# A change to a kernel

A Trainium2 kernel in raw Bass. Each change is traced through the code before it is run; then its result is given, and at the end why.

## The inputs

From the reference program:

~~~python
D_MODEL = 1024
BATCH = 1
SEQ = 512
DEPTH = 2
N_EVEN = (DEPTH + 1) // 2
N_ODD = DEPTH // 2
HG_HEADS = 4
HG_DK = 128
HG_DV = 128
HG_WIDTH = HG_HEADS * HG_DK
HG_CHUNK = 32
CV_CH = D_MODEL - HG_HEADS * HG_DV
CV_K = 31
IN_COLS = 4 * HG_WIDTH + 2 * CV_CH
POOL_WINDOWS = (2, 4, 8, 16)
POOL_GROUPS = len(POOL_WINDOWS)
POOL_CH = D_MODEL // POOL_GROUPS
MEM_LEN = 256
XA_HEADS = 4
XA_DH = D_MODEL // XA_HEADS
D_FF = -(-(8 * D_MODEL) // (3 * 256)) * 256
ALPHA = (2 * DEPTH) ** 0.25
BETA = (8 * DEPTH) ** -0.25
LN_EPS = 1e-5
RMS_EPS = 1e-6
N_A_LAYERS = DEPTH // 2
N_B_LAYERS = DEPTH - N_A_LAYERS
GLA_HEADS = 4
GLA_KEY_DIM = D_MODEL // 2
GLA_VAL_DIM = D_MODEL
GLA_HK = GLA_KEY_DIM // GLA_HEADS
GLA_HV = GLA_VAL_DIM // GLA_HEADS
GLA_GATE_RANK = 16
GLA_GATE_NORM = 16.0
GLA_CHUNK = 64
A_PROJ = 2 * GLA_KEY_DIM + 2 * GLA_VAL_DIM + GLA_GATE_RANK
SWA_HEAD_DIM = 64
SWA_Q_HEADS = D_MODEL // SWA_HEAD_DIM
SWA_GROUP = 8
SWA_KV_HEADS = SWA_Q_HEADS // SWA_GROUP
def setup_inputs(seed=0):
    out = dict(first_inputs(seed))
    for name, value in second_inputs(seed + 1).items():
        if name != "x":
            out[name + "_2"] = value
    return out
def setup_inputs(seed=0):
    import zlib
    import numpy as np
    out = dict(_drawn_inputs(seed))
    spreads = {}
    factors = {'lb_param': 4.502,
     'mem_ln_g': 8.0,
     'mem_ln_b': 3.469,
     'hg_norm_g': 8.0,
     'cv_b': 5.804,
     'cv_ln_g': 8.0,
     'cv_ln_b': 8.0,
     'pool_scale': 6.3,
     'a_onorm_2': 4.872,
     'kv_norm_2': 8.0,
     'b_sinks_2': 35.172,
     'ln_mlp_2': 3.784,
     'ln_final_2': 7.449}
    for name, (base, spread) in spreads.items():
        noise = np.random.default_rng([zlib.crc32(name.encode()), seed]).standard_normal(out[name].shape)
        drawn = base * np.exp(spread * noise) if base else spread * noise
        out[name] = __import__('jax').numpy.asarray(drawn.astype(out[name].dtype))
    for name, factor in factors.items():
        out[name] = (out[name] * factor).astype(out[name].dtype)
    return out
~~~

## The kernel

This version passes the check below. Parts that the changes do not touch are left out, as marked.

~~~python
import math
from contextlib import ExitStack
import numpy as np
import concourse.bass as bass
from concourse import mybir
F32 = mybir.dt.float32
F32R = mybir.dt.float32r
U32 = mybir.dt.uint32
ACT = mybir.ActivationFunctionType
ALU = mybir.AluOpType
AX = mybir.AxisListType
D, T, P = 1024, 512, 128
KT = D // P
TT = T // P
MEM = 256
MT = MEM // P
# ... lines 17 to 20 left out
HEADS = 4
# ... lines 22 to 31 left out
UNITS = {}
N_UNITS = 0
for _name, _n in STAGES:
    UNITS[_name] = N_UNITS
# ... lines 36 to 82 left out
FILL = {}
def side(n):
    return (n + (n > UNITS["skv"])) % 2
def plan_banks():
    used, full = [0] * 8, [0] * 8
    def fill(key, bank, unit=None):
        FILL[key] = (bank, used[bank], 0, unit, full[bank] + 1, 0)
        used[bank] += 1
        full[bank] += unit is None
# ... lines 92 to 95 left out
        for key, b, unit in fills:
# ... lines 97 to 102 left out
    def pair(stage, j):
        n = UNITS[stage] + j
        fill((stage, j, 0), 2 * side(n))
        fill((stage, j, 1), 2 * side(n) + 1, n)
# ... lines 107 to 117 left out
    def gla():
        for h in range(HEADS + 1):
# ... lines 120 to 122 left out
            for head in (0, 1) if h == 0 else (h + 1,):
                if head < HEADS:
                    fill(("gla", "scores", head), 4)
                    fill(("gla", "kend", head), 5)
            if h < HEADS:
                fill(("gla", "o", h, 0), 6)
# ... lines 129 to 152 stand in the diff
                step(j - 2)
            pair(stage, j)
        for s in range(2, steps):
# ... lines 156 to 204 left out
            c += k + 1
        for f in downs(name, "last", c):
            fill(*f)
# ... lines 208 to 214 stand in the diff
            pairs("mixo", 4)
        else:
            def pool_values(g):
# ... lines 218 to 269 left out
SUMMED = 2
POOL_TILES = 4 * KT
HG_FILLER = [("mk0", j) for j in range(4)] + [("mv0", j) for j in range(4)]
# ... lines 273 to 281 left out
        self.eng, self.sem, self.n, self.i, self.per = eng, sem, 0, None, 0
    def step(self, ins):
        ins.then_inc(self.sem, 1)
        self.n += 1
        return self.n
    def wait(self, n=None):
        self.eng.wait_ge(self.sem, at(self.i, self.per, self.n if n is None else n))
# ... lines 289 to 297 left out
    def next(self, name, k=1):
        self.n[name] = self.n.get(name, 0) + k
        self.eng.wait_ge(self.sems[name], self.n[name])
    def skip(self, name, k):
        self.n[name] = self.n.get(name, 0) + k
SIGNALS = [
    "first_hi", "first_lo",
    "x_hi",
    "tile_ready",
# ... lines 307 to 330 left out
def build(nc, x, mem, params, consts, table, w_gk2, sinks, w, out):
    scratch = nc.dram_tensor("rel_scratch", [16, P, 384], F32, kind="Internal").ap()
    with ExitStack() as ctx:
        def sb(stack, name, shape, dt=F32):
            return stack.enter_context(nc.sbuf_tensor(name, shape, dt))
        def new_sem(name):
            return ctx.enter_context(nc.semaphore(name))
        sem = {n: new_sem(n) for n in SIGNALS}
# ... lines 339 to 352 left out
        ident = sb(ctx, "ident", [P, P])
        ones = sb(ctx, "ones", [P, P])
# ... lines 355 to 362 left out
        rsum = sb(ctx, "rsum", [P, 2, TT])
        rsnk = sb(ctx, "rsnk", [P, 2, TT])
        rinv = sb(ctx, "rinv", [P, 2, TT])
        hdec = sb(ctx, "hdec", [P, 2, 16])
        hmask = gmask = sb(ctx, "mask", [P, P])
        nskb = sb(ctx, "nskb", [P, 16])
        eps = sb(ctx, "eps", [P, 1])
# ... lines 370 to 376 left out
        kend_hg = sb(alias, "kend_hg", [P, KT, T])[:, KT // 2:, :]
# ... lines 378 to 381 left out
        sum_x = sb(ctx, "sum_x", [P, T])
        sum_q = sb(ctx, "sum_q", [P, T])
        sq = sb(ctx, "sq", [P, 2, T])
        vh1 = sb(alias, "vh1", [P, D], F32R)
        alias.close()
        mean = sb(ctx, "mean", [P, T])
        rstd = sb(ctx, "rstd", [P, T])
# ... lines 389 to 391 left out
        mk = sb(first, "mk", [P, KT, MEM])
        vl0 = sb(alias, "vl0", [P, MT * D], F32R)
        alias.close()
        mv = sb(first, "mv", [P, MT * D])
        mixer = ExitStack()
        hb = sb(mixer, "hb", [P, HEADS, T])
        hk = sb(mixer, "hk", [P, HEADS, T])
        hq = sb(mixer, "hq", [P, HEADS, T])
# ... lines 400 to 406 stand in the diff
        mixer.close()
        mk1 = sb(first, "mk1", [P, KT, MEM])
        vl1 = sb(alias, "vl1", [P, MT * D], F32R)
# ... lines 410 to 468 left out
        bias = sb(swa_mem, "bias", [P, 16, 2 * P])
# ... lines 470 to 478 left out
        def bank(key):
            return banks[FILL[key][0]]
        def wait_full(eng, key, i=None):
            b, _, _, unit, n, per = FILL[key]
            if unit is None:
                eng.wait_ge(bank_full[b], at(i, per, n))
            else:
                eng.wait_ge(unit_used, at(i, per, unit + 1))
        def wait_free(eng, key, i=None):
            b, n, per = FILL[key][:3]
            if n:
                eng.wait_ge(bank_free[b], at(i, per, n))
        def wait_drained(eng, key, i=None):
            b, n, per = FILL[key][:3]
            eng.wait_ge(bank_free[b], at(i, per, n + 1))
        def free(ins, key):
            ins.then_inc(bank_free[FILL[key][0]], 1)
        def col(name, k=0):
            c = COL[name] + k
            return prm[:, c:c + 1]
        LN_TAIL = {"mixn0": "mix", "mixn1": "mix", "xan0": "xa", "xan1": "xa", "ffnn0": "ffn", "ffnn1": "ffn"}
        def pair_keys(stage, n=4):
# ... lines 501 to 573 left out
        def _(pe):
            seen = Seen(pe, sem)
            def mm(dst, a, b, start, stop):
                return pe.matmul(dst, a, b, start=start, stop=stop)
# ... lines 578 to 581 left out
            def full(ins, key):
                b, _, _, unit, _, _ = FILL[key]
                ins.then_inc(bank_full[b] if unit is None else unit_used, 1)
# ... lines 585 to 589 left out
                seen.next("tile_ready")
# ... lines 591 to 693 left out
            def mem_src(k):
                return memh[:, k, :], meml[:, k, :]
            def filler(stage):
                for j in range(2):
                    if stage[:2] == "mk":
# ... lines 699 to 787 stand in the diff
                    wait_free(pe, ("gla", "scores", h))
                    for t in range(TT):
                        a = slice(t * P, (t + 1) * P)
                        last = mm(bank(("gla", "scores", h))[:, a], gk[:, h, a], gq[:, h, a], True, True)
                    full(last, ("gla", "scores", h))
                    wait_free(pe, ("gla", "kend", h))
# ... lines 794 to 797 left out
                def within_chunks(h, half):
                    key = ("gla", "o", h, half)
                    wait_free(pe, key)
                    for s in range(2):
                        t = 2 * half + s
                        mm(bank(key)[:, s * 2 * P:(s + 1) * 2 * P], sum_x[:, t * P:(t + 1) * P],
                           gv[:, t, h * 2 * P:(h + 1) * 2 * P], s == 0, False)
                def state_steps(h, t):
                    for c in range(2):
                        if 2 * t + c == 2 * TT - 1:
                            continue
                        key = ("gla", "ds", h, 2 * t + c)
                        wait_free(pe, key)
                        r = slice(64 * c, 64 * c + 64)
                        full(mm(bank(key)[:, 0:2 * P], kT[r, t * P:(t + 1) * P],
                                gv[r, t, h * 2 * P:(h + 1) * 2 * P], True, True), key)
                def across_chunks(h, t):
                    key = ("gla", "o", h, t // 2)
                    for c in range(2):
# ... lines 817 to 819 left out
                        wait_drained(pe, ("gla", "ds", h, i - 1))
# ... lines 821 to 824 left out
                def feature_major(h):
                    for half in range(2):
                        wait_drained(pe, ("gla", "o", h, half))
                    for d in range(2):
                        key = ("gla", "oT", h, d)
                        wait_free(pe, key)
                        for t in range(TT):
                            last = pe.transpose(bank(key)[:, t * P:(t + 1) * P], osc[:, t, d * P:(d + 1) * P], ident[:, :])
                        full(last, key)
# ... lines 834 to 981 left out
            feature_unit("q", 1)
            token_half("v", 0, 0, xtile, TT)
            token_half("v", 0, 1, xtile, TT)
# ... lines 985 to 991 stand in the diff
                    pe.wait_ge(w_lo_ready, c + 1)
                    for m in range(2):
                        wait_free(pe, ("mixo", j, m))
                for k in tiles:
                    if ready:
                        ready(k)
                    for m in range(2):
                        last = mm3(bank(("mixo", j, m))[:, :], weights(c, k * 256 + m * P, P), xtile(k), k == 0, k == KT - 1)
# ... lines 1000 to 1005 stand in the diff
            mixed(0, range(4, KT), tile_ready)
            mixed(1, range(4, KT))
            feature_unit("mixo", 2)
# ... lines 1009 to 1145 left out
                    half_unit("sq", 1 + it // 4, it // 2 % 2, range(4 * (it % 2), 4 * (it % 2) + 4), ytile)
# ... lines 1147 to 1194 left out
            feature_unit("sq", 0, ytile, ready=tile_and_sums("r2"))
# ... lines 1196 to 1212 left out
        def _(act):
            seen = Seen(act, sem)
            steps = Tally(act, act_steps)
            def give(ins, name):
                ins.then_inc(sem[name], 1)
# ... lines 1218 to 1230 left out
            def drain(key, dst, src, func=ACT.Copy, i=None, **kw):
                wait_full(act, key, i)
                free(act.activation(dst, src, func, **kw), key)
            def drain_pair(stage, j, dst, n=T, func=ACT.Copy, **kw):
                for m in range(2):
                    drain((stage, j, m), dst(m), bank((stage, j, m))[:, 0:n], func, **kw)
# ... lines 1237 to 1240 left out
            def high(k, src, scale=None, dst=None):
                kw = {} if scale is None else {"scale": scale}
                give(act.activation((xh if dst is None else dst)[:, k, :], src, ACT.Copy, **kw), "x_hi")
# ... lines 1244 to 1247 left out
            def root_mean_square(key, n):
                wait_full(act, key)
                free(act.activation(rstd[:, :], bank(key)[:, :], ACT.Ln, scale=1.0 / n, bias=eps[:, :]), key)
                wait_drained(act, key)
                give(act.activation(rstd[:, :], rstd[:, :], ACT.Exp, scale=-0.5), "rstd_ready")
# ... lines 1253 to 1320 left out
            def chunks(name, final_squares=True):
# ... lines 1322 to 1326 left out
                def up(tag, c, chunk, i=None):
                    if not (gate and tag == "first"):
                        split_hi(c + 1, i, per)
                    if gate:
                        for m in range(2):
                            key = (name, tag, "g", m)
                            drain(key, sil[:, m, :], bank(key)[:, :], ACT.Silu, i)
                        split_hi(c + 2, i, per)
                    for m in range(2):
# ... lines 1336 to 1338 left out
                        else:
                            act.wait_ge(sem["hf_ready"], at(i, 4, 2 * (base - 2 * FFN_CHUNKS + chunk) + m + 1))
# ... lines 1341 to 1362 left out
                for k in range(KT):
                    wait_drained(act, (name, "last", "d", k))
                    if name == "mlp0":
                        high(k, xs[:, k, :], col("kvn", k))
                    else:
# ... lines 1368 to 1437 stand in the diff
                    if h == 0:
                        seen.next("b_ready", HEADS)
                    if h:
                        seen.next("kq_ready")
                        wait_full(act, ("gla", "kend", h - 1))
                    give(act.activation(geb[:, :], gb[:, h, :], ACT.Exp, scale=1.0 / 16.0), "eb_ready")
                    give(act.activation(genb[:, :], gb[:, h, :], ACT.Exp, scale=-1.0 / 16.0), "eb_ready")
                def scaled_rows(h, half):
# ... lines 1446 to 1448 left out
                    for s in range(2):
                        t = 2 * half + s
                        last = act.activation(osq[:, s, :], bank(key)[:, s * 2 * P:(s + 1) * 2 * P], ACT.Square,
                                              accum_out=rsum[:, h % 2, t:t + 1])
                    steps.step(last)
                    steps.wait()
                    steps.step(act.activation(r, rsum[:, h % 2, 2 * half:2 * half + 2], ACT.Ln, scale=1.0 / (2 * P), bias=eps[:, :]))
                    steps.wait()
                    steps.step(act.activation(r, r, ACT.Exp, scale=-0.5))
                    steps.wait()
# ... lines 1459 to 1463 left out
                def outputs(h):
                    for d in range(2):
                        wait_drained(act, ("gla", "oT", h, d))
                        high(2 * h + d, mh[:, h % 2, d, :])
                prepare(0)
                last_values()
                for h in range(HEADS):
                    drain(("gla", "kend", h), kT[:, :], bank(("gla", "kend", h))[:, :])
# ... lines 1472 to 1487 left out
            def cross_attention(l):
                name = f"xa{l}"
                def step(h):
# ... lines 1491 to 1499 left out
                    if h < HEADS:
                        seen.next("rowmax_ready")
                        for t in range(TT):
                            key = (name, "s", h, t // 2)
                            last = act.activation(pr[:, h % 2, t, :], bank(key)[:, (t % 2) * MEM:(t % 2 + 1) * MEM], ACT.Exp,
                                                  bias=rmax[:, h % 2, t:t + 1], accum_out=rsum[:, h % 2, t:t + 1])
# ... lines 1506 to 1523 left out
            act.activation(w_hi[:, 0, UNIT // 2:], w_raw[:, 0, UNIT // 2:], ACT.Copy).then_inc(w_hi_ready, 1)
            for k in range(4, KT):
                if k % 2 == 0:
                    act.wait_ge(x_loaded[k // 2 + 1], 16)
# ... lines 1528 to 1534 stand in the diff
            split_hi(U + 2)
            split_hi(U + 3)
            drain_pair("ag1", 0, lambda m: cacc[:, 2 + m, :], func=ACT.Sigmoid)
# ... lines 1538 to 1556 left out
            drain_pair("q", 0, lambda m: hq[:, m, :])
# ... lines 1558 to 1562 left out
            steps.wait()
            give(act.activation(memh[:, :, :].rearrange("p k t -> p (k t)"), mk[:, :, :].rearrange("p k t -> p (k t)"), ACT.Copy), "memn_ready")
            drain_pair("q", 1, lambda m: hq[:, 2 + m, :])
# ... lines 1566 to 1568 left out
            def values_out():
                for t in range(TT):
                    drain(("v", 0, t), hv[:, t, :], bank(("v", 0, t))[:, :])
            split_hi(UNITS["v"] + 1)
            split_hi(UNITS["v"] + 2)
            def conv_squares():
# ... lines 1575 to 1582 stand in the diff
                steps.step(act.activation(cacc[:, k, :], cacc[:, k, :], ACT.Silu, scale=col("cv_g", k), bias=col("cv_lb", k)))
                steps.wait()
                high(4 + k, cacc[:, k, :])
            act.preload_act_table_set("natural_log_exp_and_others")
            residual(pair_keys("mixo"), UNITS["mixo"], 4, None, first=1)
            for l in range(2):
# ... lines 1589 to 1591 left out
                queries_ahead(lambda j: j and split_hi(UNITS[f"xq{l}"] + j + 1),
                              lambda j: drain_pair(f"xq{l}", j, lambda m: qf[:, 2 * j + m, :], scale=0.0625),
# ... lines 1594 to 1600 left out
                if l == 0:
                    n = UNITS[FILLER["ffnn0"]] + 2
                    seen.skip("tile_ready", POOL_TILES)
                    def values_out(g):
                        for half in range(2):
                            key = ("pool", "z", g, half)
                            drain(key, zt[:, g, 2 * half:2 * half + 2, :],
                                  bank(key)[:, :].rearrange("p (t n) -> p t n", t=2))
                    def scaled(k):
                        seen.next("tile_ready")
# ... lines 1611 to 1725 left out
        def _(dve):
# ... lines 1727 to 1729 left out
            def give(ins, name):
                ins.then_inc(sem[name], 1)
                made[name] = made.get(name, 0) + 1
# ... lines 1733 to 1749 left out
            def rest(k, src, gain=None, hi=None, lo=None):
                h, l = (xh if hi is None else hi)[:, k, :].bitcast(F32), (xl if lo is None else lo)[:, k, :]
                seen.next("x_hi")
                if gain is None:
                    return dve.tensor_tensor(l, src, h, ALU.subtract)
                return dve.scalar_tensor_tensor(l, src, gain, h, ALU.mult, ALU.subtract)
# ... lines 1756 to 1766 left out
            def add_to_sums(k, has_mean, x_at, tiles=KT, late=SUMMED):
                if k == 0 or k >= tiles - late:
                    return
                if has_mean:
                    add_to_sum_x(k, x_at)
                add_to_sum_q(k, tiles, late)
# ... lines 1773 to 1796 left out
                            give(rest(k, xs[:, k, :], col(gain, k), yh, yl), "tile_ready")
                        sums_behind(k, keys, has_mean, 0 if gain else 1)
                    for k in () if not gain or j == n_units - 1 else (2 * j, 2 * j + 1):
                        give(rest(k, xs[:, k, :], col(gain, k), yh, yl), "tile_ready")
# ... lines 1801 to 1860 left out
                give(rest(k, xs[:, k, :]), "tile_ready")
# ... lines 1862 to 1932 left out
            def conv_taps(pair):
                done = [0, 0]
                for j in range(TAPS):
                    for m in range(2):
# ... lines 1937 to 1939 left out
                        if j == 0:
                            ins = dve.tensor_scalar(a, u, wj, col("cv_b", ct), ALU.mult, ALU.add)
                        else:
                            dve.wait_ge(dve_steps, done[m])
                            ins = dve.scalar_tensor_tensor(a, u, wj, a, ALU.mult, ALU.add)
# ... lines 1945 to 1949 left out
            conv = {"it": iter(())}
            def taps(n):
# ... lines 1952 to 2051 stand in the diff
                def prepare(h):
                    dec = hdec[:, h % 2, 0:8]
                    seen.next("eb_ready", 2)
# ... lines 2055 to 2057 left out
                    steps.wait()
# ... lines 2059 to 2061 left out
                def state_steps(h, t):
                    for c in range(2):
# ... lines 2064 to 2067 left out
                        src = bank(key)[:, 0:2 * P]
                        to = gs[:, ((i + 1) % 8) * 2 * P:((i + 1) % 8 + 1) * 2 * P]
# ... lines 2070 to 2072 left out
                        else:
                            wait_drained(dve, ("gla", "ds", h, i - 1))
# ... lines 2075 to 2082 left out
                def outputs(h):
                    for d in range(2):
                        give(rest(2 * h + d, mh[:, h % 2, d, :]), "tile_ready")
                def masked_scores(h):
                    key = ("gla", "scores", h)
                    wait_full(dve, key)
                    free(dve.copy_predicated(sum_x[:, :].rearrange("p (t s) -> p t s", t=TT),
                                             gmask[:, :].bitcast(U32).unsqueeze(1).broadcast_to([P, TT, P]),
                                             bank(key)[:, :].rearrange("p (t s) -> p t s", t=TT)), key)
# ... lines 2092 to 2110 left out
            def cross_attention(l):
                name = f"xa{l}"
                def step(h, unit=None):
# ... lines 2114 to 2131 left out
                    if h < HEADS:
# ... lines 2133 to 2138 left out
                        steps.wait()
# ... lines 2140 to 2154 left out
                give(rest(k, xs[:, k, :]), "tile_ready")
# ... lines 2156 to 2158 left out
                give(rest(k, xs[:, k, :]), "tile_ready")
            dve.wait_ge(w_hi_ready, 1)
            first_rest(slice(UNIT // 2, UNIT)).then_inc(w_lo_ready, 1)
            for k in range(4, KT):
                give(rest(k, xs[:, k, :]), "tile_ready")
# ... lines 2164 to 2166 left out
            steps.wait()
            steps.step(dve.tensor_tensor(lbm[:, :], lbm[:, :], lbp[:, 2, :], ALU.max))
            steps.wait()
# ... lines 2170 to 2172 left out
            steps.wait()
            steps.step(dve.tensor_tensor(lbm[:, :], lbm[:, :], lbs[:, 2, :], ALU.add))
            steps.wait()
            steps.step(dve.reciprocal(lbm[:, :], lbm[:, :]))
            steps.wait()
            steps.step(dve.tensor_tensor(lb0[:, :], lbs[:, 0, :], lbm[:, :], ALU.mult))
# ... lines 2179 to 2185 stand in the diff
                    wait_full(dve, key)
                    wait_drained(dve, (gates, 0, m))
# ... lines 2188 to 2190 left out
            def memory_sums():
# ... lines 2192 to 2195 left out
                steps.wait()
# ... lines 2197 to 2200 left out
                steps.wait()
# ... lines 2202 to 2235 left out
            steps.wait()
# ... lines 2237 to 2250 left out
                wait_drained(dve, ("q", j, 1))
            dve.wait_ge(hmask_loaded, 16)
            def clear_kpad():
# ... lines 2254 to 2261 stand in the diff
            residual(pair_keys("mixo"), UNITS["mixo"], 4, True, ALPHA, first=1)
            for l in range(2):
                stage = FILLER[f"mixn{l}"]
# ... lines 2265 to 2488 left out
~~~

## The check

Each version is built for the chip and then run in the instruction-level simulator with its race detector on. The run must end, and the outputs must be finite and agree with the reference within bounds. A version can fail by a data race, a semaphore race, a deadlock, NaN or inf, wrong values, a read of memory that it has not written, or a refusal by the build. The simulator fills memory that was never written with NaN and refuses most reads of bytes that still belong to an earlier tile. The race detector takes semaphore waits and drains, with what follows from them, as order. Queue order serves between TensorE's matmuls and transposes, except in the row-tile case below; on another engine it does not order a compute instruction's write after an earlier compute instruction's read, whatever the distance. It also counts as data races, when nothing orders them, two engines on one PSUM bank and 32-partition quadrant, reads included; two matmuls from different row tiles of one tiling mode into one bank and quadrant; and two Pool instructions in which different Q7 cores both read or both write the same 16 partitions, the cores being counted from each operand's start partition. A wait on an engine's compute instruction covers its earlier compute instructions. Most reads of SBUF or PSUM bytes last written under another tensor's name are refused, padding included.

## Change 1, to the kernel above

~~~diff
--- before.py
+++ after.py
@@ -129,24 +129,28 @@
                 fill(("gla", "o", h, 1), 7)
                 for i in range(2 * TT - 1):
                     fill(("gla", "ds", h, i), i % 4)
-    def linear_attention(name, filler):
+    def recurrence():
         for h in range(HEADS):
-            fill((name, "scores", h), 4)
-            fill((name, "kend", h), 5)
-            if filler and filler[2 * h][0] == "mk0":
-                pair(*filler[2 * h])
-            elif filler:
+            if h == 0:
+                fill(("hg", "scores", 0), 4)
+                fill(("hg", "kend", 0), 5)
+            fill(("hg", "o", h), 6 + h % 2)
+            fill(("hg", "ds", h, 0), 4)
+            fill(("hg", "ds", h, 1), 5)
+            if h < 2:
+                pair("mk0", 2 * h)
+            else:
                 token_pair("mv0", h - 2, MT)
             if h:
-                fill((name, "ssq", h - 1), 6 + (h - 1) % 2)
-            fill((name, "o", h, 0), 6 + h % 2)
-            fill((name, "ds", h, 0), 4)
-            fill((name, "ds", h, 1), 5)
-            if filler and filler[2 * h + 1][0] == "mk0":
-                pair(*filler[2 * h + 1])
-            fill((name, "ds", h, 2), 4)
-            fill((name, "ds", h, 3), 5)
-        fill((name, "ssq", HEADS - 1), 6 + (HEADS - 1) % 2)
+                fill(("hg", "oT", h - 1), 6 + (h - 1) % 2)
+            fill(("hg", "ds", h, 2), 4)
+            fill(("hg", "ds", h, 3), 5)
+            if h < 2:
+                pair("mk0", 2 * h + 1)
+            if h + 1 < HEADS:
+                fill(("hg", "scores", h + 1), 4)
+                fill(("hg", "kend", h + 1), 5)
+        fill(("hg", "oT", HEADS - 1), 4)
     def queries_ahead(stage, step, steps):
         for j in range(4):
             if j >= 2:
@@ -208,7 +212,7 @@
     pairs("ag0", 1), pairs("a0", 1), pairs("ag1", 1), pairs("f", 2)
     norm("memn")
     pairs("g", 2), pairs("a1", 1), pairs("q", 2), token_pair("v", 0, TT)
-    linear_attention("hg", HG_FILLER)
+    recurrence()
     norm("cvn")
     for l in range(2):
         if l == 0:
@@ -400,7 +404,7 @@
         hv = sb(mixer, "hv", [P, TT, HEADS * P])
         hg = sb(mixer, "hg", [P, HEADS, T])
         cacc = sb(mixer, "cacc", [P, 4, T])
-        hs = sb(mixer, "hs", [P, 8 * P])
+        hs = sb(mixer, "hs", [P, 15 * P])
         heb = sb(mixer, "heb", [P, T])
         henb = sb(mixer, "henb", [P, T])
         cu = sb(mixer, "cu", [P, 2, TAPS - 1 + T])
@@ -699,89 +703,73 @@
                         feature_unit(stage, j, mem_src, MEM)
                     else:
                         token_half(stage, 0, j, mem_src, MT)
-            def linear_attention(name, chunk, q, k, states, kend, kpad, v_at, dv, filler):
-                cpt = P // chunk
-                slots = 8
-                w_ = dv * P
+            def recurrence():
                 def unit(j):
-                    if filler:
-                        stage, jj = filler[j]
-                        if stage == "mk0":
-                            feature_unit(stage, jj, mem_src, MEM)
-                        else:
-                            token_half(stage, jj // 2, jj % 2, mem_src, MT)
-                def square_sum(h):
-                    key = (name, "ssq", h)
-                    seen.next("osq_ready")
-                    wait_free(pe, key)
-                    for d in range(dv):
-                        last = mm(bank(key)[:, :], ones[:, :], sq[:, 1 - d, :], d == 0, d == dv - 1)
-                    full(last, key)
+                    stage, jj = HG_FILLER[j]
+                    if stage == "mk0":
+                        feature_unit(stage, jj, mem_src, MEM)
+                    else:
+                        token_half(stage, jj // 2, jj % 2, mem_src, MT)
                 def open_head(h):
                     seen.next("kq_ready")
-                    wait_free(pe, (name, "scores", h))
+                    wait_free(pe, ("hg", "scores", h))
                     for t in range(TT):
                         a = slice(t * P, (t + 1) * P)
-                        last = mm(bank((name, "scores", h))[:, a], k[:, h, a], q[:, h, a], True, True)
-                    full(last, (name, "scores", h))
-                    wait_free(pe, (name, "kend", h))
+                        last = mm(bank(("hg", "scores", h))[:, a], hk[:, h, a], hq[:, h, a], True, True)
+                    full(last, ("hg", "scores", h))
+                    wait_free(pe, ("hg", "kend", h))
                     for t in range(TT):
                         a = slice(t * P, (t + 1) * P)
-                        last = pe.transpose(bank((name, "kend", h))[:, a], kend[:, a], ident[:, :])
-                    full(last, (name, "kend", h))
+                        last = pe.transpose(bank(("hg", "kend", h))[:, a], henb[:, a], ident[:, :])
+                    full(last, ("hg", "kend", h))
+                def within_chunks(h):
+                    wait_drained(pe, ("hg", "scores", h))
+                    wait_free(pe, ("hg", "o", h))
+                    for t in range(TT):
+                        a = slice(t * P, (t + 1) * P)
+                        mm(bank(("hg", "o", h))[:, a], sum_x[:, a], hv[:, t, h * P:(h + 1) * P], t == 0, False)
+                def state_steps(h, t):
+                    key = ("hg", "ds", h, t)
+                    wait_free(pe, key)
+                    for c in range(4 if t < TT - 1 else 3):
+                        last = mm(bank(key)[:, c * P:(c + 1) * P], kend_hg[:, t, c * P:(c + 1) * P],
+                                  hv[:, t, h * P:(h + 1) * P], True, True)
+                    full(last, key)
+                def across_chunks(h):
+                    key = ("hg", "o", h)
+                    for t in range(TT):
+                        wait_drained(pe, ("hg", "ds", h, t))
+                        for c in range(4):
+                            i = 4 * t + c
+                            if i == 0:
+                                continue
+                            last = mm(bank(key)[32 * c:32 * c + 32, t * P:(t + 1) * P], hq[:, h, i * 32:(i + 1) * 32],
+                                      hs[:, (i - 1) * P:i * P], False, t == TT - 1)
+                    full(last, key)
+                def feature_major(h):
+                    key = ("hg", "oT", h)
+                    wait_drained(pe, ("hg", "o", h))
+                    wait_free(pe, key)
+                    for t in range(TT):
+                        a = slice(t * P, (t + 1) * P)
+                        last = pe.transpose(bank(key)[:, a], rstd[:, a], ident[:, :])
+                    full(last, key)
+                open_head(0)
                 for h in range(HEADS):
-                    open_head(h)
+                    within_chunks(h)
+                    wait_drained(pe, ("hg", "kend", h))
+                    state_steps(h, 0)
+                    state_steps(h, 1)
                     unit(2 * h)
                     if h:
-                        square_sum(h - 1)
-                    wait_drained(pe, (name, "scores", h))
-                    for d in range(dv):
-                        wait_free(pe, (name, "o", h, d))
-                        for t in range(TT):
-                            a = slice(t * P, (t + 1) * P)
-                            mm(bank((name, "o", h, d))[:, a], v_at(t, h * w_ + d * P, P), sum_x[:, a], t == 0, False)
-                    wait_drained(pe, (name, "kend", h))
-                    def state_steps(t):
-                        key = (name, "ds", h, t)
-                        wait_free(pe, key)
-                        for c in range(cpt):
-                            if t * cpt + c == T // chunk - 1:
-                                break
-                            last = mm(bank(key)[:, c * w_:(c + 1) * w_], kpad[:, t, c * P:(c + 1) * P],
-                                      v_at(t, h * w_, w_), True, True)
-                        full(last, key)
-                    def across_chunks(t):
-                        wait_drained(pe, (name, "ds", h, t))
-                        for c in range(t * cpt, (t + 1) * cpt):
-                            if c == 0:
-                                continue
-                            a = slice(c * chunk, (c + 1) * chunk)
-                            for d in range(dv):
-                                s = (c % slots) * w_ + d * P
-                                end = c == T // chunk - 1
-                                last = mm(bank((name, "o", h, d))[:, a], states[:, s:s + P], q[:, h, a], False, end)
-                                if end:
-                                    full(last, (name, "o", h, d))
-                        if t == 1 and filler:
-                            last.then_inc(sem["inter_done"], 1)
-                    if filler:
-                        state_steps(0)
-                        state_steps(1)
-                        unit(2 * h + 1)
-                        across_chunks(0)
-                        state_steps(2)
-                        across_chunks(1)
-                        state_steps(3)
-                    else:
-                        for t in range(TT):
-                            state_steps(t)
-                        across_chunks(0)
-                        across_chunks(1)
-                    across_chunks(2)
-                    across_chunks(3)
-                if filler:
-                    square_sum(HEADS - 1)
-                return square_sum
+                        feature_major(h - 1)
+                    state_steps(h, 2)
+                    state_steps(h, 3)
+                    unit(2 * h + 1)
+                    if h + 1 < HEADS:
+                        open_head(h + 1)
+                    across_chunks(h)
+                return feature_major
             def gated_attention():
                 def open_head(h):
                     seen.next("kq_ready")
@@ -985,7 +973,7 @@
             pe.wait_ge(ident_loaded, 16)
             seen.next("mem_ready")
             wait_drained(pe, ("v", 0, 3))
-            linear_attention("hg", 32, hq, hk, hs, henb, kend_hg, lambda t, c, n: hv[:, t, c:c + n], 1, HG_FILLER)
+            last_of_mixer = recurrence()
             def mixed(j, tiles, ready=None):
                 c = UNITS["mixo"] + j
                 if tiles[0] == 0:
@@ -1000,6 +988,7 @@
                         if k == KT - 1:
                             full(last, ("mixo", j, m))
             mixed(0, range(0, 3), tile_ready)
+            last_of_mixer(HEADS - 1)
             layer_norm_sums("cvn", lambda k: cacc[:, k, :], lambda k: pe.wait_ge(sem["conv_ready"], k + 1), 4, all_tiles=True)
             mixed(0, range(3, 4), tile_ready)
             mixed(1, range(0, 4))
@@ -1368,70 +1357,71 @@
                         square(k, xs[:, k, :])
                         if name == "ffn1" and k == KT - 2:
                             split_hi(UNITS["gq"])
-            def linear_attention(name, chunk, b_, eb, kend, kpad, scale, dv, out_tile, filler, last_values, before_last=None):
+            def recurrence():
                 def prepare(h):
                     if h == 0:
                         seen.next("b_ready", HEADS)
                     if h:
                         seen.next("kq_ready")
-                        wait_full(act, (name, "kend", h - 1))
-                    give(act.activation(eb[:, :], b_[:, h, :], ACT.Exp, scale=scale), "eb_ready")
-                    give(act.activation(kend[:, :], b_[:, h, :], ACT.Exp, scale=-scale), "eb_ready")
+                        wait_full(act, ("hg", "kend", h - 1))
+                    give(act.activation(heb[:, :], hb[:, h, :], ACT.Exp), "eb_ready")
+                    give(act.activation(henb[:, :], hb[:, h, :], ACT.Exp, scale=-1.0), "eb_ready")
                 def unit(j):
-                    if filler:
-                        stage, jj = filler[j]
-                        c = UNITS[stage] + jj
-                        split_hi(c + 1)
-                        if stage == "mk0":
-                            drain_pair(stage, jj, lambda m: mk[:, 2 * jj + m, :], MEM)
-                        else:
-                            for t in range(MT * (jj % 2)):
-                                f = t * D + jj // 2 * T
-                                drain((stage, jj // 2, t), mv[:, f:f + T], bank((stage, jj // 2, t))[:, :])
-                def finish(h):
-                    root_mean_square((name, "ssq", h), dv * P)
-                def outputs(h):
-                    for d in range(dv):
-                        seen.next("y_ready")
-                        high(dv * h + d, out_tile(h, d))
-                prepare(0)
-                last_values()
-                seen.next("kpad_ready")
-                for h in range(HEADS):
-                    key = (name, "kend", h)
+                    stage, jj = HG_FILLER[j]
+                    c = UNITS[stage] + jj
+                    split_hi(c + 1)
+                    if stage == "mk0":
+                        drain_pair(stage, jj, lambda m: mk[:, 2 * jj + m, :], MEM)
+                    else:
+                        for t in range(MT * (jj % 2)):
+                            f = t * D + jj // 2 * T
+                            drain((stage, jj // 2, t), mv[:, f:f + T], bank((stage, jj // 2, t))[:, :])
+                def padded_keys(h):
+                    key = ("hg", "kend", h)
                     wait_full(act, key)
-                    for c in range(P // chunk):
-                        r = slice(c * chunk, (c + 1) * chunk)
-                        last = act.activation(kpad[r, :, c * P:(c + 1) * P],
+                    for c in range(4):
+                        r = slice(c * 32, (c + 1) * 32)
+                        last = act.activation(kend_hg[r, :, c * P:(c + 1) * P],
                                               bank(key)[r, :].rearrange("p (t n) -> p t n", t=TT), ACT.Copy)
                     free(last, key)
+                def scaled_rows(h):
+                    key = ("hg", "o", h)
+                    r = rinv[:, h % 2, :]
+                    wait_full(act, key)
+                    for t in range(TT):
+                        a = slice(t * P, (t + 1) * P)
+                        last = act.activation(mean[:, a], bank(key)[:, a], ACT.Square, accum_out=rsum[:, h % 2, t:t + 1])
+                    steps.step(last)
+                    steps.wait()
+                    steps.step(act.activation(r, rsum[:, h % 2, :], ACT.Ln, scale=1.0 / P, bias=eps[:, :]))
+                    steps.wait()
+                    steps.step(act.activation(r, r, ACT.Exp, scale=-0.5))
+                    steps.wait()
+                    for t in range(TT):
+                        a = slice(t * P, (t + 1) * P)
+                        last = act.activation(rstd[:, a], bank(key)[:, a], ACT.Copy, scale=rinv[:, h % 2, t:t + 1])
+                    free(last, key)
+                def outputs(h):
+                    wait_drained(act, ("hg", "oT", h))
+                    high(h, hq[:, h, :])
+                prepare(0)
+                values_out()
+                seen.next("kpad_ready")
+                padded_keys(0)
+                for h in range(HEADS):
                     unit(2 * h)
-                    if h >= 2 and not filler:
-                        outputs(h - 2)
-                    if h and filler:
-                        finish(h - 1)
                     if h + 1 < HEADS:
                         prepare(h + 1)
                     else:
                         seen.next("kq_ready")
-                    if h and not filler:
-                        finish(h - 1)
-                    if h and filler:
+                    if h:
                         outputs(h - 1)
                     unit(2 * h + 1)
-                    for d in range(dv):
-                        wait_full(act, (name, "o", h, d))
-                        last = act.activation(sq[:, 1 - d, :], bank((name, "o", h, d))[:, :], ACT.Square)
-                    give(last, "osq_ready")
-                    for d in range(dv):
-                        drain((name, "o", h, d), out_tile(h, d), bank((name, "o", h, d))[:, :])
-                if filler:
-                    split_hi(UNITS["mixo"] + 1)
-                else:
-                    outputs(HEADS - 2)
-                finish(HEADS - 1)
-                if before_last:
-                    before_last()
+                    if h + 1 < HEADS:
+                        padded_keys(h + 1)
+                    scaled_rows(h)
+                split_hi(UNITS["mixo"] + 1)
+                conv_squares()
                 outputs(HEADS - 1)
             def gated_attention(last_values):
                 def prepare(h):
@@ -1528,7 +1518,7 @@
                 high(k, xs[:, k, :])
             seen.next("lbd_ready")
             give(act.activation(lbs[:, :, :], lbs[:, :, :], ACT.Exp), "lbe_ready")
-            sga = hs[:, :].rearrange("p (m t) -> p m t", m=2)
+            sga = hs[:, 0:2 * T].rearrange("p (m t) -> p m t", m=2)
             U = UNITS["ag0"]
             split_hi(U + 1)
             drain_pair("ag0", 0, lambda m: sga[:, m, :], func=ACT.Sigmoid)
@@ -1575,8 +1565,7 @@
                 for k in range(4):
                     seen.next("conv_ready")
                     square(k, cacc[:, k, :])
-            linear_attention("hg", 32, hb, heb, henb, kend_hg, 1.0, 1, lambda h, d: hq[:, h, :], HG_FILLER,
-                             values_out, conv_squares)
+            recurrence()
             mean_stats("cvn", 512)
             for k in range(4):
                 seen.next("zn_ready")
@@ -1952,100 +1941,72 @@
                 for _ in range(n):
                     if next(conv["it"], 0) == 0:
                         return
-            def linear_attention(name, chunk, q, k, b_, eb, kend, mask, states, dv, out_tile, gate_at, gain_at, filler, after_first=None, before_last=None):
-                cpt = P // chunk
-                nch = T // chunk
-                slots = 8
-                w_ = dv * P
+            def recurrence():
                 def prepare(h):
-                    dec = hdec[:, h % 2, 0:nch]
+                    dec = hdec[:, h % 2, :]
                     seen.next("eb_ready", 2)
-                    dve.tensor_tensor(q[:, h, :], q[:, h, :], eb[:, :], ALU.mult)
-                    steps.step(dve.tensor_copy(dec, eb[:, :].rearrange("p (c t) -> p c t", t=chunk)[:, :, chunk - 1]))
-                    steps.step(dve.tensor_tensor(k[:, h, :], k[:, h, :], kend[:, :], ALU.mult))
+                    dve.tensor_tensor(hq[:, h, :], hq[:, h, :], heb[:, :], ALU.mult)
+                    steps.step(dve.tensor_copy(dec, heb[:, :].rearrange("p (c t) -> p c t", t=32)[:, :, 31]))
+                    steps.step(dve.tensor_tensor(hk[:, h, :], hk[:, h, :], henb[:, :], ALU.mult))
                     steps.wait()
-                    give(dve.tensor_tensor(kend[:, :].rearrange("p (c t) -> p c t", t=chunk),
-                                           k[:, h, :].rearrange("p (c t) -> p c t", t=chunk),
-                                           dec.unsqueeze(2).broadcast_to([P, nch, chunk]), ALU.mult), "kq_ready")
+                    give(dve.tensor_tensor(henb[:, :].rearrange("p (c t) -> p c t", t=32),
+                                           hk[:, h, :].rearrange("p (c t) -> p c t", t=32),
+                                           dec.unsqueeze(2).broadcast_to([P, 16, 32]), ALU.mult), "kq_ready")
                 def unit(j):
-                    if filler:
-                        stage, jj = filler[j]
-                        split_lo(UNITS[stage] + jj + 1)
+                    stage, jj = HG_FILLER[j]
+                    split_lo(UNITS[stage] + jj + 1)
+                def masked_scores(h):
+                    key = ("hg", "scores", h)
+                    wait_full(dve, key)
+                    free(dve.copy_predicated(sum_x[:, :].rearrange("p (t s) -> p t s", t=TT),
+                                             hmask[:, :].bitcast(U32).unsqueeze(1).broadcast_to([P, TT, P]),
+                                             bank(key)[:, :].rearrange("p (t s) -> p t s", t=TT)), key)
                 def state_steps(h, t):
-                    key = (name, "ds", h, t)
-                    dec = hdec[:, h % 2, :]
+                    key = ("hg", "ds", h, t)
                     wait_full(dve, key)
-                    n = min(cpt, nch - 1 - t * cpt)
-                    for c in range(n):
-                        i = t * cpt + c
-                        src = bank(key)[:, c * w_:(c + 1) * w_]
-                        to = states[:, ((i + 1) % slots) * w_:((i + 1) % slots + 1) * w_]
-                        if t == 2 and c == n - 1 and nch > slots:
-                            seen.next("inter_done")
+                    for i in range(4 * t, min(4 * t + 4, 4 * TT - 1)):
+                        src, to = bank(key)[:, i % 4 * P:(i % 4 + 1) * P], hs[:, i * P:(i + 1) * P]
                         if i == 0:
                             ins = dve.tensor_copy(to, src)
                         else:
-                            ins = dve.scalar_tensor_tensor(to, states[:, (i % slots) * w_:(i % slots + 1) * w_],
-                                                           dec[:, i:i + 1], src, ALU.mult, ALU.add)
-                        if c == n - 1:
+                            ins = dve.scalar_tensor_tensor(to, hs[:, (i - 1) * P:i * P], hdec[:, h % 2, i:i + 1], src,
+                                                           ALU.mult, ALU.add)
+                        if i % 4 == 3 or i == 4 * TT - 2:
                             free(ins, key)
                             wait_drained(dve, key)
                         else:
                             steps.step(ins)
                             steps.wait()
                 def normed(h):
-                    seen.next("rstd_ready")
-                    for d in range(dv):
-                        o = out_tile(h, d)
-                        steps.step(dve.tensor_tensor(o, o, rstd[:, :], ALU.mult))
-                        steps.wait()
-                        give(dve.scalar_tensor_tensor(o, o, gain_at(h, d), gate_at(h, d), ALU.mult, ALU.mult), "y_ready")
+                    key = ("hg", "oT", h)
+                    wait_full(dve, key)
+                    free(dve.scalar_tensor_tensor(hq[:, h, :], bank(key)[:, :], col("hg_g", h), hg[:, h, :],
+                                                  ALU.mult, ALU.mult), key)
                 def outputs(h):
-                    for d in range(dv):
-                        give(rest(dv * h + d, out_tile(h, d)), "tile_ready")
+                    give(rest(h, hq[:, h, :]), "tile_ready")
                 prepare(0)
-                if after_first:
-                    after_first()
+                clear_kpad()
+                taps(6)
+                masked_scores(0)
                 for h in range(HEADS):
-                    key = (name, "scores", h)
-                    wait_full(dve, key)
-                    free(dve.copy_predicated(sum_x[:, :].rearrange("p (t s) -> p t s", t=TT),
-                                             mask.bitcast(U32).unsqueeze(1).broadcast_to([P, TT, P]),
-                                             bank(key)[:, :].rearrange("p (t s) -> p t s", t=TT)), key)
-                    if h == 0:
-                        taps(10)
                     unit(2 * h)
                     taps(2)
-                    if h >= 2 and not filler:
-                        outputs(h - 2)
-                    taps(2)
-                    if h + 1 < HEADS and not filler:
-                        prepare(h + 1)
                     state_steps(h, 0)
-                    if h and filler:
-                        normed(h - 1)
                     state_steps(h, 1)
-                    if h and filler:
-                        outputs(h - 1)
-                    if not filler:
-                        state_steps(h, 2)
-                        state_steps(h, 3)
-                        if h:
-                            normed(h - 1)
-                        continue
                     if h + 1 < HEADS:
                         prepare(h + 1)
+                    taps(3)
+                    if h:
+                        normed(h - 1)
+                        outputs(h - 1)
                     state_steps(h, 2)
                     state_steps(h, 3)
                     unit(2 * h + 1)
-                    taps(3)
-                if filler:
-                    taps(2)
-                else:
-                    outputs(HEADS - 2)
+                    taps(4)
+                    if h + 1 < HEADS:
+                        masked_scores(h + 1)
                 taps(99)
-                if before_last:
-                    before_last()
+                add_to_sums(1, False, lambda k: cacc[:, k, :], 4)
                 normed(HEADS - 1)
                 outputs(HEADS - 1)
             def gated_attention():
@@ -2179,7 +2140,7 @@
             steps.wait()
             steps.step(dve.tensor_scalar(lb1[:, :], lb0[:, :], -1.0, 1.0, ALU.mult, ALU.add))
             split_lo(UNITS["ag0"] + 1)
-            sga = hs[:, :].rearrange("p (m t) -> p m t", m=2)
+            sga = hs[:, 0:2 * T].rearrange("p (m t) -> p m t", m=2)
             def conv_input(stage, gates, src):
                 for m in range(2):
                     key = (stage, 0, m)
@@ -2254,8 +2215,7 @@
                 taps(4)
                 wait_full(dve, ("v", 0, 3))
                 give(dve.memset(kend_hg, 0.0), "kpad_ready")
-            linear_attention("hg", 32, hq, hk, hb, heb, henb, hmask[:, :], hs, 1, lambda h, d: hq[:, h, :],
-                             lambda h, d: hg[:, h, :], lambda h, d: col("hg_g", h), HG_FILLER, clear_kpad, lambda: add_to_sums(1, False, lambda k: cacc[:, k, :], 4))
+            recurrence()
             own("conv_ready")
             split_lo(UNITS["mixo"] + 1)
             normalise("cvn", 512, lambda k: cacc[:, k, :], 4, lambda k: give(rest(4 + k, cacc[:, k, :]), "tile_ready"))
~~~

### Trace

1. The diff in order.
 - plan_banks: `recurrence` replaces `linear_attention`; fills on banks 4, 5, 6, 7 and the mk0/mv0 pairs; `ssq` goes, `oT` comes.
 - SBUF: `hs` grows from 8*P to 15*P columns.
 - TensorE: o becomes token-major with `hq` stationary and `hs` moving; `feature_major` transposes `rstd`; head 3's transpose comes after `mixed(0, range(0, 3), ...)`.
 - ScalarE: `padded_keys`, `scaled_rows` (writes `mean`, `rsum`, `rinv`, `rstd`), `outputs` after the drain of `oT`.
 - `sga` becomes a slice of `hs`.
 - VectorE: 15 state slots, `masked_scores` moved, `normed` reads `oT` out of PSUM, `taps` counts changed.

2. Space. `hs` grows by 7*128*4 = 3584 bytes per partition. The total cannot be formed from the printed lines; the layout has aliases. The growth is under 4 KiB, and nothing printed shows the limit.

3. Bank fill order against TensorE order. For head h the engine issues o(h), ds0, ds1, unit 2h, oT(h-1), ds2, ds3, unit 2h+1, scores(h+1), kend(h+1), across. Fills: o, ds0 (bank 4), ds1 (5), unit, oT(h-1), ds2 (4), ds3 (5), unit, scores (4), kend (5). For h >= 2, `token_pair("mv0", h - 2, MT)` stands once, covering units 2h and 2h+1 as halves; HG_FILLER gives mv0 j = 0..3 at unit indices 4..7, so `jj // 2` is h-2. These agree. The old planner's `filler[2 * h + 1]` also made only one token_pair for each head.

4. Banks 6 and 7: o(0)=6, o(1)=7, oT(0)=6, o(2)=6, oT(1)=7, o(3)=7, oT(2)=6, then oT(3)=bank 4. The engine's order: o0; o1, oT0; o2, oT1; o3, oT2; oT3 after mixo begins. Does any fill wait on a release that depends on it? o(2) needs oT(0) freed by `normed(0)`, which runs in VectorE's h=1 trip before state_steps(1,2). TensorE has issued oT(0) by then. No cycle there. mixo pairs use `side(n)` banks 0 to 3, so oT(3) on 4 does not meet them.

5. Deadlock trace, head 0. VectorE: prepare(0), clear_kpad, taps, masked_scores(0). ScalarE: prepare(0), values_out, waits kpad_ready, padded_keys(0). TensorE: open_head(0), waits scores drained, o, kend drained, ds0, ds1, unit 0. VectorE unit(0), states 0 and 1, then prepare(1), which awaits eb_ready. ScalarE prepare(1) follows unit(0) and waits kq_ready 1 and kend(0) full. VectorE: states 2, 3. TensorE ds2 waits bank 4's ds0 drained: met. Unit 1, open_head(1) takes kq_ready 2, then waits until bank 4's ds2 is freed. ScalarE padded_keys(1) waits kend(1) full, then scaled_rows(0) waits o(0) full. TensorE across(0) waits ds drained. VectorE masked_scores(1) waits scores(1) full. All progress.

6. Is `kend_hg` overwritten by padded_keys(1) while state matmuls of head 0 read it? It waits kend(1) full, which TensorE completes after state_steps(0,3). A wait on an engine's compute instruction covers its earlier compute instructions. `sum_x` in masked_scores(1): scores(1) full follows within_chunks(0). Both close.

7. `hs` reuse: state_steps(1,0) writes slots 0..3 while across_chunks(0) may still read them? VectorE waits ds(1,0) full. TensorE issues ds(1,0) after across_chunks(0). Covered. `hq` head h+1 in prepare(h+1) is a different plane; `normed(h-1)` writes `hq[:, h-1, :]`, last read by across(h-1), and oT(h-1) full follows it. `outputs` reads hq on ScalarE after oT drained. VectorE's `rest` reads hq after `seen.next("x_hi")`, which ScalarE gives only after that drain, so the write is complete.

8. `henb`: prepare(h+1) on ScalarE waits kend(h) full and kq_ready. `heb`: kq_ready covers VectorE's earlier reads of it. `hdec` alternates by h % 2: prepare(h+1) writes the other half, while states 2 and 3 of h read their own. prepare(h+2) rewrites half h % 2 after head h's last state read, on VectorE itself; queue order does not serve there, but `wait_drained(dve, key)` for ds(h,3) covers it.

9. `rstd` and `mean`. scaled_rows(h+1) writes `rstd` while feature_major(h) reads it? scaled_rows(h+1) waits o(h+1) full, which TensorE reaches after oT(h). Closed. `mean` is a discard buffer rewritten each head by the same engine: a write after a write, separated by the `steps.wait()` on the last Square. For `rsum` and `rinv` with h % 2, the Ln read is closed by its step wait, and the Copy reads of rinv by a later `wait_drained(act, ("hg", "oT", h))` for h, which needs the o release. `mean` and `rstd` at "cvn": does mean_stats write `rstd` while the transpose of head 3 reads it? ScalarE runs outputs(3), with its drain of oT(3), before `mean_stats`. VectorE waits through normed(3). Closed.

10. Matmul in across_chunks: output partitions 32c, K = 128, M = 32, N = 128, column tile 32c. `hq[:, h, ...]` stationary is [128, 32], `hs` moving [128, 128]. One row group covers all, so no row-tile conflict. Accumulation: within_chunks uses start at t == 0 only over 128 partitions, clearing the whole bank; t = 1..3 overwrite; the column tiles add on set bits. Chunk 0 is skipped, as there is no state before it. Stop is set for t = 3 alone, and `last_mm` has no effect by the Trainium skill's PSUM page. The oT transposes use four separate column ranges.

11. Values: o[token, v] = sum over s of scores[s, token] v[s]: stationary sum_x[s, t] gives tokens on partitions. Correct. State moving is [k, v], from kend_hg (tokens by k) stationary and v moving. Slot i holds the state after chunk i, and chunk i reads slot i-1. `hdec` column i decays slot i-1. The old code put it in (i+1) % 8 with dec i: equal. RMS over 128 columns by token: scale 1/P with `accum_out`. Gain and gate follow in feature-major form. Correct.

12. Does an `eps` or table matter? Ln, Exp, Square and Copy were used by root_mean_square before. The conv part: `conv_squares` stands before outputs(3) and waits conv_ready. VectorE gives it before normed(3). `square` writes `sq`, with releases by sums on VectorE.

13. Head 3's end as a cycle question. TensorE after across(3): `mixed(0, range(0, 3), tile_ready)` needs tile_ready for heads 0..2, given in VectorE's trips 1..3, and `w_lo_ready` c+1 and wait_free of mixo banks.ScalarE gives the first half of that weight in unit(7), and VectorE the second in its own unit(7), both before masked work ends. Then `last_of_mixer(3)` waits for o(3) drained; scaled_rows(3) precedes conv_squares on ScalarE, so a two-slot `sq` stalling on the later sums cannot block it. VectorE's normed(3) waits oT(3) full, and TensorE issues that before `layer_norm_sums`. No cycle.

14. Signals removed. `osq_ready`, `inter_done`, and this path's `rstd_ready` and `y_ready` lose giver and taker together. The `inter_done` guard was for slot wrap, and 15 slots do not wrap. First write of `mean` and `rstd` in scaled_rows(0) against VectorE's memory-norm reads: o(0) full follows scores(0) drained, a VectorE increment after those reads. Closed. The sigmoid data in hs[:, 0:1024] is read by VectorE before that same release, and the first state write follows a wait on ds(0,0) full, hence ordered.

15. Legality of base partition 96 for a matmul output without a named position: the Trainium skill's TensorE page allows column starts 0/32/64/96. What the builder infers from `pe.matmul(dst, a, b, ...)` is not printed. VectorE takes one PSUM input in `normed` and SBUF gate and gain. That is allowed.

16. Weighing. No printed race, cycle or stale read remains. The riskiest new access is `rstd` as the transposes' source, closed by scaled_rows waiting on the next o full and by the drain of oT(3). What remains is the 32-row column tile at 96 and the ungated space total. The forecast is a pass.

Verdict before the run: it passes the check (chance of passing: 71 in 100).

### Result

The version passed the check. It also gave the right result on a Trainium2 chip.

## Why change 1 passed

A near version deadlocked:

~~~text
DeadlockException: Deadlock detected!
simulate(): machine quiescent with 26 timeline(s) still parked — deadlock:
  Core 0: DVE waits for PE, PE waits for ACT, ACT waits for DVE.
  The program has branches, so an instruction said to be still to come may never run.
  Core 0: DVE is stuck at I-9763 (TensorCopy, kernel.py:1970): bank_full4 (Sem172) is 7 and must be >= 8. PE I-1138 (Matmult, kernel.py:581) would
~~~

From that version to this one:

~~~diff
--- before.py
+++ after.py
@@ -1403,5 +1403,5 @@
                     free(last, key)
                 def outputs(h):
-                    seen.next("y_ready")
+                    wait_drained(act, ("hg", "oT", h))
                     high(h, hq[:, h, :])
                 prepare(0)
@@ -1981,7 +1981,6 @@
                     key = ("hg", "oT", h)
                     wait_full(dve, key)
-                    dve.scalar_tensor_tensor(hq[:, h, :], bank(key)[:, :], col("hg_g", h), hg[:, h, :],
-                                             ALU.mult, ALU.mult).then_inc(sem["y_ready"], 1)
-                    made["y_ready"] = made.get("y_ready", 0) + 1
+                    free(dve.scalar_tensor_tensor(hq[:, h, :], bank(key)[:, :], col("hg_g", h), hg[:, h, :],
+                                                  ALU.mult, ALU.mult), key)
                 def outputs(h):
                     give(rest(h, hq[:, h, :]), "tile_ready")
~~~

The easiest place to break is the shared count of each output bank. `recurrence()` in the planner gives bank 6 to o(0), then oT(0), then o(2). Since `wait_free` waits until `bank_free` reaches the number of earlier fills, o(2) cannot start until both o(0) and oT(0) have been released. `normed` makes the second release, with `free(dve.scalar_tensor_tensor(...), key)`. ScalarE's `wait_drained(act, ("hg", "oT", h))` reads the same count. This rule comes from the code.

The near version incremented `y_ready` there instead, so oT(0) was never released. Likely, TensorE then stopped at `wait_free(pe, ("hg", "o", h))` for head 2, where the next release that the code still makes on that bank is ScalarE's, of o(2) itself. ScalarE likely sat in `outputs(1)` at `seen.next("y_ready")`, which needs `normed(1)` from VectorE's h = 2 trip. The message shows VectorE at a `TensorCopy` with `bank_full4` at 7 of 8. In `state_steps` that copy is the `i == 0` branch, likely ds(2,0), which TensorE issues only after o(2). That matches the printed cycle: DVE waits for PE, PE for ACT, ACT for DVE. The message names the engines and the copy but not the TensorE wait.

The trace in hindsight. The forecast was right. Step 4 decided it: o(2) needs oT(0) released by `normed(0)`, the release missing in the near version.

Step 10 is false in "One row group covers all": K = 128 spans all four 32-row strips. Its finding of no row-tile conflict stands. Step 3 is false in its last sentence: in the old planner the branch on `filler[2 * h]` made the one `token_pair`, for heads 2 and 3 only, and the branch on `filler[2 * h + 1]` made none; the count of one still agrees. Step 12 is false in giving Square and Copy to `root_mean_square`: its printed lines use Ln and Exp, and the old `linear_attention` used Square and, through `drain`, Copy. Step 13 is false in "both before masked work ends": VectorE's unit(7) comes in trip 3, after masked_scores(3), the last one, at the end of trip 2.

Steps 12, 13 and 14 rested partly on left-out lines: where `conv_ready` is given, the unit order in `STAGES`, and the memory norm's reads. The pass settles step 2's space doubt, and the pass with the chip run settles step 15's doubt over an output at partition 96.

To carry over. When a new product is planned into a counted PSUM bank, check that its last reader increments that bank's release count, and follow the next fill of the same bank to the wait that needs it.
